# A change to a kernel

A Trainium2 kernel in raw Bass. Each change is traced through the code before it is run; then its result is given, and at the end why.

## The inputs

From the reference program:

~~~python
D_MODEL = 1024
BATCH = 1
SEQ = 512
DEPTH = 2
HEAD_DIM = 64
N_DIFF_HEADS = 6
DIFF_QK_DIM = HEAD_DIM // 2
N_GQA_HEADS = 6
N_GQA_KV_HEADS = 2
GQA_GROUP = N_GQA_HEADS // N_GQA_KV_HEADS
N_MEM_HEADS = 4
N_MEM = 256
GRID_W = 64
Q_BLOCK = 128
ROPE_THETA = 10000.0
NORM_EPS = 1e-6
DIFF_W = N_DIFF_HEADS * HEAD_DIM
GQA_W = N_GQA_HEADS * HEAD_DIM
GQA_KV_W = N_GQA_KV_HEADS * HEAD_DIM
MEM_W = N_MEM_HEADS * HEAD_DIM
D_MIX = DIFF_W + GQA_W + MEM_W
IN_SIZES = [DIFF_W, DIFF_W, DIFF_W, DIFF_W, GQA_W, GQA_KV_W, GQA_KV_W, GQA_W, MEM_W, MEM_W]
D_IN = sum(IN_SIZES)
IN_OFFSETS = [int(v) for v in np.cumsum(IN_SIZES)[:-1]]
N_MIXERS = 4
D_FF = 2816
EPS = 1e-6
S5_GROUP = 16
S5_GROUPS = D_MODEL // S5_GROUP
S5_STATE = 64
DT_MIN = 1e-3
DT_MAX = 1e-1
CONV_W = 31
GM_CHUNK = 128
GM_E = 2 * D_MODEL
GM_HEADS = 8
AT_HEADS = D_MODEL // HEAD_DIM
PATTERNS = ((128, 1), (512, 4), (2048, 16))
N_PATTERNS = len(PATTERNS)
BLOCK = 128
NUM_BUCKETS = 32
MAX_DISTANCE = 2048
def setup_inputs(seed=0):
    out = dict(first_inputs(seed))
    for name, value in second_inputs(seed + 1).items():
        if name != "x":
            out[name + "_2"] = value
    return out
def setup_inputs(seed=0):
    import zlib
    import numpy as np
    out = dict(_drawn_inputs(seed))
    spreads = {}
    factors = {'gqa_q_norm': 8.0,
     'gqa_k_norm': 8.0,
     'mem_norm': 8.0,
     's5_a_re_2': 200.0,
     's5_b_glu_2': 24.809,
     'cv_b_in_2': 8.0,
     'cv_dw_b_2': 6.848,
     'cv_ln_b_2': 8.0,
     'cv_b_out_2': 7.793,
     'diff_lambda': 4.411,
     'diff_subln': 8.0,
     's5_a_im_2': 38.928,
     's5_log_dt_2': 41.472,
     's5_b_re_2': 54.216,
     's5_b_im_2': 53.84,
     's5_c_re_2': 53.992,
     's5_c_im_2': 53.744}
    for name, (base, spread) in spreads.items():
        noise = np.random.default_rng([zlib.crc32(name.encode()), seed]).standard_normal(out[name].shape)
        drawn = base * np.exp(spread * noise) if base else spread * noise
        out[name] = __import__('jax').numpy.asarray(drawn.astype(out[name].dtype))
    for name, factor in factors.items():
        out[name] = (out[name] * factor).astype(out[name].dtype)
    return out
~~~

## The kernel

This version passes the check below. Parts that the changes do not touch are left out, as marked.

~~~python
import math
from contextlib import ExitStack
import numpy as np
import concourse.bass as bass
from concourse import mybir
ALU = mybir.AluOpType
ACT = mybir.ActivationFunctionType
F32 = mybir.dt.float32
F32R = mybir.dt.float32r
AX = mybir.AxisListType.X
P = 128
T = 512
D = 1024
KD = D // P
# ... lines 15 to 17 left out
CONV_W = 31
CONV_PAD = CONV_W - 1
GROUPS, GCH, STATES = 64, 16, 64
CL = 8
# ... lines 22 to 33 left out
LAMBDA0 = [0.8 - 0.6 * math.exp(-0.3 * l) for l in range(2)]
# ... lines 35 to 78 left out
def program(nc, io, stages=FULL):
    ctx = ExitStack()
    with ctx:
        def sb(name, shape, dt=F32, stack=ctx):
            return stack.enter_context(nc.sbuf_tensor(name, shape, dt))
        def sem(name):
            return ctx.enter_context(nc.semaphore(name))
        first_block, cells = block_plan(stages)
        X = sb("X", [P, KD, T])
# ... lines 88 to 91 left out
        rms = sb("rms", [P, T])
# ... lines 93 to 97 left out
        ident = sb("ident", [P, P])
        ones = sb("ones", [P, P])
        eps_c = sb("eps_c", [P, 2])
        vecT = sb("vecT", [P, 256])
        dwT = sb("dwT", [P, CONV_W * KD])
# ... lines 103 to 106 left out
        lamb = sb("lamb", [P, 2, P])
        lamv = sb("lamv", [P, 2, 4])
        nlam = sb("nlam", [P, 2])
        headg = sb("headg", [P, 6])
# ... lines 111 to 122 left out
        work1 = sb("work1", [P, 2, T])
# ... lines 124 to 180 left out
        XN = sb("XN", [P, 4, D], F32, rb)
        vrow = sb("vrow", [P, 4, P], F32, rb)
        lamrow = sb("lamrow", [1, 2, P], F32, rb)
# ... lines 184 to 207 left out
        a_rows = sb("a_rows", [P, 2, P], F32, rb)
        dt_row = sb("dt_row", [1, GROUPS], F32, rb)
# ... lines 210 to 254 left out
        bank = [ctx.enter_context(nc.psum_tensor(f"bank{i}", [P, T], F32)) for i in range(8)]
        stat = bank[7]
        H = T // 2
        HALF = (slice(0, H), slice(H, T))
        raw_in = [sem("raw_in0"), sem("raw_in1")]
        h_done = sem("h_done")
        l_done = sem("l_done")
# ... lines 262 to 273 stand in the diff
        o_even = sem("o_even")
        o_odd = sem("o_odd")
        stored = sem("stored")
        VEC_ROWS = [
            [("pre_norm", 16), ("post_norm", 16), ("mem_norm", 16), ("norm_pre_2", 48), ("s5_d_2", 8),
             ("s5_b_glu_2", 8), ("cv_dw_b_2", 8)],
            [("norm_post_2", 48), ("cv_b_in_2", 16), ("cv_ln_g_2", 8), ("cv_ln_b_2", 8), ("cv_b_out_2", 8)],
        ]
        VEC_ROW1 = sum(r for _, r in VEC_ROWS[1])
        COL = {}
        for n, group in enumerate(VEC_ROWS):
            row = 128 * n
            for name, rows in group:
# ... lines 287 to 293 stand in the diff
            c = COL[name] + KD * n + k
            return vecT[:, c:c + 1]
        ADDS = {
# ... lines 297 to 309 left out
        def ss(s, name):
            if name not in sems:
                sems[name] = sem(f"n_{name}")
            return sems[name]
        def at(s, name, n):
            for x in stages[:stages.index(s)]:
                n += ADDS["all"].get(name, 0) + ADDS[kind(x)].get(name, 0)
            return n
# ... lines 318 to 322 left out
        def split_h(act, b, slot, n, used):
            act.wait_ge(raw_in[slot], (b - slot) * 8 + 16)
            if not isinstance(b, int) or b >= 2:
                act.wait_ge(mm_done, used)
            act.activation(WH[:, slot, 0:n * P], raw[:, slot, 0:n * P], ACT.Copy).then_inc(h_done, 1)
        def split_l(dve, b, slot, n):
            dve.wait_ge(h_done, b + 1)
            dve.tensor_tensor(WL[:, slot, 0:n * P], raw[:, slot, 0:n * P], WH[:, slot, 0:n * P].bitcast(F32),
                              ALU.subtract).then_inc(l_done, 1)
# ... lines 332 to 338 left out
        def half_l(dve, s, b, slot, i):
# ... lines 340 to 343 left out
            dve.tensor_tensor(WL[:, slot, HALF_W[i]], raw[:, slot, HALF_W[i]], WH[:, slot, HALF_W[i]].bitcast(F32),
                              ALU.subtract).then_inc(l_done if i else ss(s, "wpart"), 1)
        def load_block(sp, b, slot, dst, src):
            if not isinstance(b, int) or b >= 2:
                sp.wait_ge(l_done, b - 1)
            sp.dma_start(dst, src).then_inc(raw_in[slot], 16)
# ... lines 350 to 356 left out
        def pe_block256(pe, b, slot, j, mh, ml, n=T, arrive=None, rows=range(KD), middle=None):
            pe.wait_ge(l_done, b + 1)
            for o in range(2):
# ... lines 360 to 364 left out
                for k in range(KD):
                    if arrive is not None and o == 0:
                        pe.wait_ge(ss(*arrive), at(*arrive, k + 1))
                    mm = mm3(pe, acc, (slot, k * 256 + o * P), mh[:, k, 0:n], ml[:, rows[k], 0:n], k == 0, k == KD - 1)
                mm.then_inc(mm_done, 1)
        def before(s):
            n = stages.index(s)
            return stages[n - 1] if n else None
        def after(s):
            n = stages.index(s) + 1
            return stages[n] if n < len(stages) else None
# ... lines 376 to 382 stand in the diff
            x_final(eng, s, 1, KD - 1)
        def lead(act, s, h, k):
            x_final(act, s, h, k)
            act.activation(XH[:, k, HALF[h]], X[:, k, HALF[h]], ACT.Copy, scale=gains(s)[0](k)).then_inc(ss(s, "xh"), 1)
        def square(act, s, h, k):
            if k >= 3:
                act.wait_ge(ss(s, "sq_use"), at(s, "sq_use", KD * h + k - 1))
            dst = ssq[:, HALF[h]] if k == 0 else sq[:, k % 2, HALF[h]]
            act.activation(dst, X[:, k, HALF[h]], ACT.Square).then_inc(ss(s, "sq_in"), 1)
        def square_to(k):
            return ssq[:, :] if k == 0 else sq[:, k % 2, :]
        def low_x(dve, s, h, k):
            dve.wait_ge(ss(s, "xh"), at(s, "xh", KD * h + k + 1))
            dve.scalar_tensor_tensor(XL[:, k, HALF[h]], X[:, k, HALF[h]], gains(s)[0](k),
                                     XH[:, k, HALF[h]].bitcast(F32), ALU.mult, ALU.subtract).then_inc(ss(s, "xl"), 1)
# ... lines 398 to 460 left out
        def yadd_dve(dve, s, h):
# ... lines 462 to 464 left out
            if not ffn:
                dve.tensor_tensor(ssq[:, HALF[h]], ssq[:, HALF[h]], work2[:, 0, HALF[h]], ALU.add)
                dve.drain()
            dve.tensor_tensor(ssq[:, HALF[h]], ssq[:, HALF[h]], (sq if ffn else work2)[:, 1, HALF[h]], ALU.add)\
# ... lines 469 to 472 left out
        def update_dve(dve, s, Y, gain, h, k):
            t = (work1, work2)[k // 2 % 2]
            dve.wait_ge(ss(s, "ybc_ok"), at(s, "ybc_ok", h + 1))
            for i in range(2):
                dve.scalar_tensor_tensor(t[:, i, HALF[h]], Y[:, k + i, HALF[h]], gain(k + i), ybank[h][:, HALF[h]],
                                         ALU.mult, ALU.mult)
            dve.drain()
# ... lines 480 to 497 stand in the diff
            evict(0)
            yrms_act(act, s, 0)
            if nxt_s is None:
# ... lines 501 to 504 left out
            lead(act, nxt_s, 0, 0)
            lead(act, nxt_s, 0, 1)
            split_h(act, b, 0, 16, step - 1)
            for k in range(2, 4):
                lead(act, nxt_s, 0, k)
                square(act, nxt_s, 0, k - 2)
# ... lines 511 to 582 left out
        def in_pair(pe, s, b, j):
            last = before(s)
            halved = last is not None and kind(last) != "ffn"
            def part(h, slot, n0, n1):
                for k in range(n0, n1):
# ... lines 588 to 596 left out
                    for o in range(2):
                        mm = mm3(pe, bank[2 * slot + o][:, HALF[h]], (slot, k * 256 + o * P), XH[:, k, HALF[h]],
                                 XL[:, k, HALF[h]], k == 0, k == KD - 1)
                        if h == 1 and k == KD - 1:
# ... lines 601 to 606 stand in the diff
                ystat_pe(pe, last, 1)
                part(0, 1, 0, 4)
                part(0, 0, 4, 6)
                ybc_pe(pe, last, 1)
# ... lines 611 to 637 left out
        PW_ = P // PH
        NQ = 9 * PH
# ... lines 640 to 646 left out
        def shifted_act(act, s):
            taps = dwT[:, :].rearrange("p (t k) -> p k t", k=KD)
            act.wait_ge(ss(s, "zpad"), 1)
            for ph in range(PH):
                rows = slice(ph * PW_, (ph + 1) * PW_)
# ... lines 652 to 656 left out
        def matrix_pool(pool, s):
# ... lines 658 to 660 left out
            shape = [P, NQ // 2, PW_]
            for m in range(NM):
                n, half = m // 2, m % 2
                w = WT[:, n, 2 * half:2 * half + 2, :].rearrange("p g q -> p (g q)")
                for i in range(4):
                    c = i * (NQ // 2)
                    pool.tensor_tensor(MB[m % SLOTS_M][:, c:c + NQ // 2, :],
                                       w[:, c:c + NQ // 2].unsqueeze(2).to_broadcast(shape),
                                       EYE[:, :].unsqueeze(1).to_broadcast(shape), ALU.mult).then_inc(ss(s, "diag"), 1)
# ... lines 670 to 695 left out
        def tab_sp(sp, s):
            sp.wait_ge(mm_done, first_step[s])
            sp.dma_start(s5cA[:, :], io["s5_c"]).then_inc(ss(s, "tab_c"), 16)
            br, bi = (io[n][0].rearrange("g p h -> p g h") for n in ("s5_b_re_2", "s5_b_im_2"))
            for dst, src in ((B1A[0:64], br), (B1A[64:128], bi), (B2A[0:64], bi), (B2A[64:128], br)):
                sp.dma_start(dst, src).then_inc(ss(s, "b_in"), 16)
# ... lines 702 to 714 left out
        def tab_pool(pool, s):
# ... lines 716 to 720 left out
            pool.tensor_tensor(SNJA, jt[:, 0], jt[:, 1], ALU.subtract).then_inc(ss(s, "phj"), 1)
# ... lines 722 to 744 left out
            pool.nop().then_inc(ss(s, "tab_ok"), 1)
# ... lines 746 to 748 left out
            for k in range(KD):
# ... lines 750 to 754 left out
                pool.tensor_tensor(CSA[:, k % 2, 1], PHA[:, :, :], PHN[:, :, :], ALU.subtract).then_inc(ss(s, "ph"), 1)
# ... lines 756 to 771 left out
        def ffn_pe(pe, s):
            b0, j0, s0 = first_block[s], tiles_before[s], first_step[s]
# ... lines 774 to 810 left out
        def ffn_act(act, s):
            b0, j0, s0 = first_block[s], tiles_before[s], first_step[s]
# ... lines 813 to 817 left out
            def silu(i, o):
# ... lines 819 to 821 left out
                act.activation(work2[:, o, :], work1[:, o, :], ACT.Silu).then_inc(ss(s, "silu"), 1)
            def hidden(i, o):
                act.wait_ge(ss(s, "hid"), at(s, "hid", 2 * i + o + 1))
                act.activation(HH[:, bass.ds(2 * i + o, 1), :], work1[:, o, :], ACT.Copy).then_inc(ss(s, "hh"), 1)
# ... lines 826 to 866 left out
            def square(o, slot):
                act.wait_ge(acc_read, j1 + o + 1)
                if not isinstance(o, int) or o >= 2:
                    act.wait_ge(ss(s, "ysq_use"), at(s, "ysq_use", o - 1))
                dst = sq[:, slot, :] if not isinstance(o, int) else square_to(o)
                act.activation(dst, YA[:, bass.ds(o, 1), :], ACT.Square).then_inc(ss(s, "ysq_in"), 1)
# ... lines 873 to 882 left out
            def sqr(h):
                act.wait_ge(mm_done, s1 + 2 * KD - 2 + 2 * h + 2)
                act.wait_ge(ss(s, "ysq_use"), at(s, "ysq_use", 6))
                act.activation(sq[:, 1, HALF[h]], bank[3 + h][:, HALF[h]], ACT.Square).then_inc(ss(s, "ysq_in"), 1)
            def evict(h):
                act.activation(YA[:, KD - 1, HALF[h]], bank[3 + h][:, HALF[h]], ACT.Copy).then_inc(acc_read, 1)
            turn_act(act, s, sqr, evict, b1 + 2 * KD, s1 + 2 * KD + 2, 4)
        def ffn_dve(dve, s):
            b0, j0, s0 = first_block[s], tiles_before[s], first_step[s]
# ... lines 892 to 896 left out
            def up1(i, o):
                dve.wait_ge(mm_done, s0 + 4 * i + o + 1)
                if not isinstance(i, int) or i >= 1:
                    dve.wait_ge(ss(s, "hl"), at(s, "hl", 2 * i + o - 1))
                dve.tensor_tensor(work1[:, o, :], bank[o][:, :], rstd[:, :], ALU.mult).then_inc(acc_read, 1)
            def up3(i, o):
                dve.wait_ge(mm_done, s0 + 4 * i + 2 + o + 1)
                dve.wait_ge(ss(s, "silu"), at(s, "silu", 2 * i + o + 1))
                dve.tensor_tensor(work1[:, o, :], bank[2 + o][:, :], rstd[:, :], ALU.mult).then_inc(acc_read, 1)
                dve.drain()
                dve.tensor_tensor(work1[:, o, :], work1[:, o, :], work2[:, o, :], ALU.mult).then_inc(ss(s, "hid"), 1)
# ... lines 908 to 982 left out
        def out_act(act, s, b, j, step, Y, bias=None):
# ... lines 984 to 990 left out
            def middle(h):
                act.wait_ge(acc_read, j + 5 + 2 * h)
                act.wait_ge(ss(s, "ysq_use"), at(s, "ysq_use", 4))
                act.activation(sq[:, :, HALF[h]], Y[:, 4:6, HALF[h]], ACT.Square).then_inc(ss(s, "ysq_in"), 1)
            def sqr(h):
# ... lines 996 to 999 left out
                if bias is None:
                    act.activation(work2[:, :, HALF[h]], pairs(acc[:, :]), ACT.Square).then_inc(ss(s, "ysq_in"), 1)
# ... lines 1002 to 1005 left out
            def evict(h):
                acc = bank[2 * h + 1]
                act.wait_ge(acc_read, j + 5 + 2 * h)
                if bias is None:
                    act.activation(Y[:, 6:8, HALF[h]], pairs(acc[:, :]), ACT.Copy).then_inc(acc_read, 1)
# ... lines 1011 to 1015 left out
        def out_dve(dve, s, b, j, step, Y, gain, bias=None, banks=range(4)):
# ... lines 1017 to 1025 left out
            def evict(h):
# ... lines 1027 to 1030 left out
                if bias is None:
                    dve.tensor_copy(Y[:, 4:6, HALF[h]], pairs(acc[:, :])).then_inc(acc_read, 1)
# ... lines 1033 to 1126 left out
        def conv_pe(pe, s):
# ... lines 1128 to 1134 left out
            pe.matmul(stat[:, :], ones[:, :], ssq[:, :], start=True, stop=True).then_inc(ss(s, "cvstat"), 1)
# ... lines 1136 to 1147 left out
        def conv_act(act, s):
            b0, j0, s0 = first_block[s], tiles_before[s], first_step[s]
# ... lines 1150 to 1198 left out
            for k in TILES_D:
                act.wait_ge(ss(s, "z"), at(s, "z", k + 1))
                last = CONV_W - 1
                act.activation(CV[:, k, :], ZP[:, k, last:last + T], ACT.Identity, bias=col("cv_dw_b_2", k),
                               scale=dwT[:, last * KD + k:last * KD + k + 1]).then_inc(ss(s, "cva"), 1)
# ... lines 1204 to 1223 left out
            act.activation(rms[:, :], stat[:, :], ACT.Copy, scale=1.0 / (P * len(FIRST))).then_inc(ss(s, "mu"), 1)
# ... lines 1225 to 1233 left out
            act.activation(work1[:, 1, :], bank[6][:, :], ACT.Square, scale=1.0 / D).then_inc(ss(s, "mu"), 1)
            act.activation(work1[:, 0, :], bank[6][:, :], ACT.Copy, scale=1.0 / D).then_inc(ss(s, "mu"), 1)
# ... lines 1236 to 1238 left out
            act.activation(rms[:, :], work2[:, 0, :], ACT.Exp, scale=-0.5).then_inc(ss(s, "sigma"), 1)
# ... lines 1240 to 1246 left out
        def conv_dve(dve, s):
            b0, j0, s0 = first_block[s], tiles_before[s], first_step[s]
# ... lines 1249 to 1277 left out
            for i in range(4):
                for o in range(2):
                    dve.wait_ge(mm_done, s0 + 4 * i + o + 1)
                    if i >= 1:
                        dve.wait_ge(ss(s, "z"), at(s, "z", 2 * i + o - 1))
                    dve.tensor_tensor(work1[:, o, :], bank[o][:, :], rstd[:, :], ALU.mult).then_inc(acc_read, 1)
# ... lines 1284 to 1286 left out
                for o in range(2):
                    dve.wait_ge(mm_done, s0 + 4 * i + 2 + o + 1)
# ... lines 1289 to 1334 left out
            for k in range(KD):
                if k >= 4:
                    dve.drain()
                dve.tensor_tensor(CV[:, k, :], CV[:, k, :], rms[:, :], ALU.mult).then_inc(ss(s, "nrm"), 1)
# ... lines 1339 to 1370 left out
        def head(h):
# ... lines 1372 to 1375 left out
            if h < 12:
                g = h - 6
                kv, row = g // 3, (g % 2) * 64
# ... lines 1379 to 1429 left out
        def ts(eng, out, in0, a, b, op0, op1=None):
            if op1 is None:
                eng.tensor_scalar(out, in0, a, None, op0)
            else:
                eng.tensor_scalar(out, in0, a, b, op0, op1)
            eng.drain()
        def tt(eng, out, a, b, op):
            eng.tensor_tensor(out, a, b, op)
            eng.drain()
# ... lines 1439 to 1451 stand in the diff
              .then_inc(ss(s, "par_t"), 1)
        def par_exp_act(act, s):
            act.wait_ge(ss(s, "par_t"), at(s, "par_t", 1))
            act.activation(DT, bank[5][:, 128:192], ACT.Exp).then_inc(ss(s, "dt"), 1)
        def par_mag_act(act, s):
            act.wait_ge(ss(s, "m_th"), at(s, "m_th", 1))
            act.activation(EX, M, ACT.Exp).then_inc(ss(s, "ex"), 1)
# ... lines 1459 to 1510 left out
        def par_ratio_dve(dve, s):
# ... lines 1512 to 1517 left out
            tt(dve, FI, FI, T0, ALU.subtract)
            dve.tensor_tensor(FI, FI, T1, ALU.mult).then_inc(ss(s, "frac"), 1)
        def attn_sp(sp, s):
            b0, l = first_block[s], int(s[4])
            wm = io["w_mem_kv"][l].rearrange("(k p) n -> p k n", p=P)
            wi = io["w_in"][l].rearrange("(k p) n -> p k n", p=P)
            def in_block(n):
# ... lines 1525 to 1533 stand in the diff
                in_block(n)
            out_sp(sp, b0 + 14, io["w_out"][l])
        def attn_pool(pool, s):
            l = int(s[4])
            if before(s) is None:
                x_all(pool, s)
            pool.dma_start(MEMN[:, :, :], io["mem"][0].rearrange("(t p) d -> p t d", p=P)).then_inc(ss(s, "mem_in"), 16)
            pool.dma_start(perm[:, :, :], io["perm_c"]).then_inc(ss(s, "mem_in"), 16)
            squares_pool(pool, s)
            pool.wait_ge(mm_done, first_step[s] + 12)
            pool.dma_start(rope[:, :, :], io["rope_c"]).then_inc(ss(s, "rope_in"), 16)
            def low_qk(n):
                x, high, low, _, _ = SPLIT[n]
                pool.wait_ge(ss(s, "qh"), at(s, "qh", n + 1))
                pool.tensor_tensor(low, x, high.bitcast(F32), ALU.subtract).then_inc(ss(s, "ql"), 1)
# ... lines 1549 to 1566 left out
        def attn_pe(pe, s):
            b0, j0, s0 = first_block[s], tiles_before[s], first_step[s]
# ... lines 1569 to 1583 left out
            def value_turn(n):
# ... lines 1585 to 1587 left out
                for t in range(4):
                    mm = pe.transpose(bank[4][:, t * P:(t + 1) * P], PR[:, VALUES[n], t * P:(t + 1) * P], ident[:, :])
                mm.then_inc(ss(s, "v_t"), 1)
            def swap(n):
                j = ROPED[n][0]
                if j >= GQ:
                    pe.wait_ge(ss(s, "gn"), at(s, "gn", j - GQ + 1))
                if n >= 2:
                    pe.wait_ge(ss(s, "roped"), at(s, "roped", n - 1))
# ... lines 1597 to 1602 stand in the diff
            pe_block256(pe, b0 + 2, 0, j0 + 4, XH, XL, middle=lambda: mem_turns(0, 3))
            mem_turns(3, 6)
            pe_block256(pe, b0 + 3, 1, j0 + 6, XH, XL, middle=lambda: mem_turns(6, KD))
            for i in range(2):
                pe_block256(pe, b0 + 4 + i, i, j0 + 8 + 2 * i, MH, ML, NMEM, arrive=(s, "ml") if i == 0 else None)
            if s == stages[0]:
# ... lines 1609 to 1611 left out
            for o in range(2):
                for t in range(2):
                    mm = pe.transpose(bank[4][:, (2 * t + o) * P:(2 * t + o + 1) * P], work2[:, o, t * P:(t + 1) * P],
                                      ident[:, :])
# ... lines 1616 to 1670 left out
            def wait_turned(eng, u):
                if by_dve_to(u):
                    eng.wait_ge(ss(s, "pt_d"), at(s, "pt_d", by_dve_to(u)))
                if by_act_to(u):
                    eng.wait_ge(ss(s, "pt_a"), at(s, "pt_a", by_act_to(u)))
# ... lines 1676 to 1741 left out
        def attn_act(act, s):
            b0, j0, s0 = first_block[s], tiles_before[s], first_step[s]
            l = int(s[4])
# ... lines 1745 to 1751 stand in the diff
            rstd_act(act, s)
            for t in range(2):
                act.wait_ge(ss(s, "mem_in"), at(s, "mem_in", 32))
                act.activation(work1[:, :, :], MEMN[:, t, :].rearrange("p (a n) -> p a n", a=2), ACT.Square,
                               accum_out=stats[:, 0, t:t + 1]).then_inc(ss(s, "msq"), 1)
# ... lines 1757 to 1762 stand in the diff
                act.activation(MH[:, k, :], bank[4 + k % 3][:, 0:NMEM], ACT.Copy, scale=col("mem_norm", k, l))\
                   .then_inc(ss(s, "mh"), 1)
            for k in range(3):
# ... lines 1766 to 1777 left out
            def head_rms(n):
                act.wait_ge(ss(s, "gln"), at(s, "gln", n + 1))
                act.activation(ms_buf(n), ms_buf(n), ACT.Exp, scale=-0.5).then_inc(ss(s, "grms"), 1)
# ... lines 1781 to 1878 left out
            def output_rms():
# ... lines 1880 to 1884 left out
                for n in range(3):
                    act.wait_ge(ss(s, "e"), at(s, "e", NORM_M + n + 1))
                    act.activation(norm_buf(n), norm_buf(n), ACT.Exp, scale=-0.5).then_inc(ss(s, "orms"), 1)
# ... lines 1888 to 1911 left out
            out_act(act, s, b0 + 14, j0 + 28, s0 + 28, YA)
        def attn_dve(dve, s):
            b0, j0, s0 = first_block[s], tiles_before[s], first_step[s]
            l = int(s[4])
            pre, post = gains(s)
            if before(s) is None:
# ... lines 1918 to 1923 stand in the diff
                dve.scalar_tensor_tensor(ML[:, k, :], bank[4 + k % 3][:, 0:NMEM], col("mem_norm", k, l),
                                         MH[:, k, :].bitcast(F32), ALU.mult, ALU.subtract).then_inc(ss(s, "ml"), 1)
            def evict(n, tiles=(0, 1)):
                for o in tiles:
                    j = BLOCKS[n][o]
                    dve.wait_ge(mm_done, s0 + acc_of(j) + 1)
# ... lines 1930 to 1935 left out
            def low_w(n):
                split_l(dve, b0 + n, n % 2, 16)
            evict(0)
            evict(1)
            dve.wait_ge(ss(s, "mrms"), at(s, "mrms", 1))
            dve.reciprocal(stats[:, 2, 0:2], stats[:, 1, 0:2])
            dve.drain()
# ... lines 1943 to 1948 stand in the diff
            evict(2)
            low_w(4)
            for k in range(3, KD):
# ... lines 1952 to 1954 left out
            for i in range(2):
                for o in range(2):
                    dve.wait_ge(mm_done, s0 + 8 + 2 * i + o + 1)
# ... lines 1958 to 1965 left out
            def turn(n):
# ... lines 1967 to 1973 left out
                dve.tensor_tensor(PR[:, j, :], PR[:, j, :], work1[:, n % 2, :], ALU.add).then_inc(ss(s, "roped"), 1)
# ... lines 1975 to 2004 left out
            dve.nop().then_inc(ss(s, "ready"), 1)
# ... lines 2006 to 2032 left out
            def outputs(h):
                row = (h % 2) * 64
# ... lines 2035 to 2049 left out
            def mix_low(k):
                j = GATES[k]
                dve.wait_ge(ss(s, "mixh"), at(s, "mixh", k + 1))
                dve.tensor_tensor(rest(j), PR[:, j, :], rest(k).bitcast(F32), ALU.subtract).then_inc(ss(s, "mixl"), 1)
# ... lines 2054 to 2089 left out
        def s5_sp(sp, s):
# ... lines 2091 to 2098 left out
            sp.dma_start(s5c[:, :], io["s5_c"]).then_inc(ss(s, "tab_in"), 16)
# ... lines 2100 to 2161 left out
        def s5_pe(pe, s):
            b0, j0, s0 = first_block[s], tiles_before[s], first_step[s]
# ... lines 2164 to 2262 left out
        def s5_act(act, s):
            b0, j0, s0 = first_block[s], tiles_before[s], first_step[s]
# ... lines 2265 to 2288 left out
            def rows(k):
# ... lines 2290 to 2333 left out
            for i in range(4):
                for o in (2 * i, 2 * i + 1):
                    act.wait_ge(mm_done, s0 + 8 + o + 1)
# ... lines 2337 to 2345 left out
        def s5_dve(dve, s):
            b0, j0, s0 = first_block[s], tiles_before[s], first_step[s]
# ... lines 2348 to 2353 left out
            def u_tile(o):
                def steps(x):
                    return x.rearrange("p (c t) -> p c t", t=CL)
                dve.wait_ge(mm_done, s0 + o + 1)
# ... lines 2358 to 2372 left out
            def matrices(k, halves=(0, 1)):
                for a in halves:
# ... lines 2375 to 2377 left out
                    shape = [P, 4, CL, GCH]
# ... lines 2379 to 2388 left out
                if a == 1:
                    dve.nop().then_inc(ss(s, "wt"), 1)
# ... lines 2391 to 2406 left out
            for k in range(KD):
# ... lines 2408 to 2435 left out
                dve.tensor_tensor(x[:, :, 1:NC], x[:, :, 1:NC], xs, ALU.subtract).then_inc(ss(s, "x"), 1)
# ... lines 2437 to 2446 left out
            for i in range(4):
                for o in (2 * i, 2 * i + 1):
                    dve.wait_ge(acc_read, j0 + 8 + o + 1)
                    dve.tensor_tensor(UN[:, o, :], UN[:, o, :], work1[:, o % 2, :], ALU.mult).then_inc(ss(s, "zz"), 1)
# ... lines 2451 to 2456 left out
        def s5_pool(pool, s):
# ... lines 2458 to 2461 left out
            def outmat(k):
                if k >= 2:
                    pool.wait_ge(ss(s, "ydone"), at(s, "ydone", k - 1))
                for a in range(2):
                    g = k * GS + 4 * a
                    shape = [P, 4, CL, GCH]
                    er, ei = (x[:, 0:CL, g:g + 4].rearrange("p j g -> p g j").unsqueeze(3).to_broadcast(shape)
                              for x in (CSJ, SNJ))
                    c1, c2 = (x[:, g:g + 4, :].unsqueeze(2).to_broadcast(shape) for x in (C1, C2))
# ... lines 2471 to 2476 left out
                pool.nop().then_inc(ss(s, "g1"), 1)
# ... lines 2478 to 2489 left out
                 "conv": (conv_sp, conv_pe, conv_act, conv_dve, conv_pool)}
        block = ctx.enter_context(nc.Block())
        x_rows = io["x"][0].rearrange("(t p) d -> p t d", p=P)
# ... lines 2493 to 2517 stand in the diff
                sp.wait_ge(o_even, t + 1)
                sp.wait_ge(o_odd, t + 1)
                sp.dma_start(out_rows[:, t, :], XN[:, t, :]).then_inc(stored, 16)
            sp.wait_ge(stored, 64)
        @block.gpsimd
        def _(pool):
            pool.memset(ident[:, :], 0.0).then_inc(ident_0, 1)
            pool.memset(ones[:, :], 1.0)
# ... lines 2526 to 2528 left out
            pool.affine_select(out=ident[:, :], in_=ident[:, :], compare_op=ALU.not_equal, fill=1.0, base=0,
                               pattern=[[-1, P]], channel_multiplier=1)
            pool.drain()
            pool.nop().then_inc(ident_ok, 1)
            for s in stages:
                STAGE[kind(s)][4](pool, s)
# ... lines 2535 to 2555 stand in the diff
            for n in range(2 * 4):
                t, c = n // 2, n % 2
                if n >= 4:
                    pe.wait_ge((o_even, o_odd)[n % 2], n // 2 - 1)
                for k in range(4 * c, 4 * c + 4):
                    x_final(pe, None, t // 2, k)
                    mm = pe.transpose(bank[n % 4][:, (k % 4) * P:(k % 4 + 1) * P], X[:, k, t * P:(t + 1) * P], ident[:, :])
# ... lines 2563 to 2572 stand in the diff
                act.wait_ge(o_tr, n + 1)
# ... lines 2574 to 2614 stand in the diff
                dve.wait_ge(o_tr, n + 1)
                dve.tensor_copy(XN[:, n // 2, 0:4 * P], bank[n % 4][:, :]).then_inc(o_even, 1)
INS = ["x", "mem", "pre_norm", "w_in", "diff_lambda", "diff_subln", "gqa_q_norm", "gqa_k_norm", "mem_norm", "w_mem_kv",
       "w_out", "post_norm", "norm_pre_2", "norm_post_2", "ffn_w1_2", "ffn_w3_2", "ffn_w2_2", "s5_w_in_2", "s5_a_re_2",
       "s5_a_im_2", "s5_log_dt_2", "s5_b_re_2", "s5_b_im_2", "s5_c_re_2", "s5_c_im_2", "s5_d_2", "s5_w_glu_2",
       "s5_b_glu_2", "s5_w_out_2", "cv_w_in_2", "cv_b_in_2", "cv_dw_2", "cv_dw_b_2", "cv_ln_g_2", "cv_ln_b_2",
       "cv_w_out_2", "cv_b_out_2"]
def kernel(**inputs):
# ... lines 2623 to 2625 left out
    arrays, io = {}, {}
    given = {name: np.ascontiguousarray(inputs[name]) for name in INS}
    given.update(shape_tables())
    for name, a in given.items():
        arrays[f"in_{name}_dram"] = a
        io[name] = nc.dram_tensor(f"in_{name}_dram", a.shape, mybir.dt.from_np(a.dtype), kind="ExternalInput").ap()
    io["out"] = nc.dram_tensor("out_dram", (1, T, D), F32, kind="ExternalOutput").ap()
# ... lines 2633 to 2635 left out
~~~

## The check

Each version is built for the chip and then run in the instruction-level simulator with its race detector on. The run must end, and the outputs must be finite and agree with the reference within bounds. A version can fail by a data race, a semaphore race, a deadlock, NaN or inf, wrong values, a read of memory that it has not written, or a refusal by the build. The simulator fills memory that was never written with NaN and refuses most reads of bytes that still belong to an earlier tile. The race detector takes semaphore waits and drains, with what follows from them, as order. Queue order serves between TensorE's matmuls and transposes, except in the row-tile case below; on another engine it does not order a compute instruction's write after an earlier compute instruction's read, whatever the distance. It also counts as data races, when nothing orders them, two engines on one PSUM bank and 32-partition quadrant, reads included; two matmuls from different row tiles of one tiling mode into one bank and quadrant; and two Pool instructions in which different Q7 cores both read or both write the same 16 partitions, the cores being counted from each operand's start partition. A wait on an engine's compute instruction covers its earlier compute instructions. Most reads of SBUF or PSUM bytes last written under another tensor's name are refused, padding included.

## Change 1, to the kernel above

~~~diff
--- before.py
+++ after.py
@@ -262,12 +262,13 @@
         mm_done = sem("mm_done")
         acc_read = sem("acc_read")
         lam_exp = sem("lam_exp")
-        vec_in = sem("vec_in")
+        first_in = sem("first_in")
         vec_t = sem("vec_t")
         vec_ok = sem("vec_ok")
         ident_0 = sem("ident_0")
         ident_ok = sem("ident_ok")
         xn_in = sem("xn_in")
+        later_in = sem("later_in")
         x_tr = sem("x_tr")
         x_ok = sem("x_ok")
         o_tr = sem("o_tr")
@@ -287,7 +288,8 @@
                 COL[name] = row
                 row += rows
         HEAD_ROWS = [("diff_subln", VEC_ROW1), ("gqa_q_norm", VEC_ROW1 + 2), ("gqa_k_norm", VEC_ROW1 + 4)]
-        VEC_DMAS = sum(len(g) for g in VEC_ROWS) + 2 + 6 + 1
+        FIRST_DMAS = 1 + len(VEC_ROWS[0])
+        LATER_DMAS = len(VEC_ROWS[1]) + 2 + 6 + 1 + 5
         DW_ROWS = CONV_W * KD // 2
         VEC_N = [sum(r for _, r in VEC_ROWS[0]), VEC_ROW1 + 6]
         def col(name, k, n=0):
@@ -376,7 +378,7 @@
         def x_final(eng, s, h, k):
             last = before(s) if s else stages[-1]
             if last is None:
-                eng.wait_ge(x_ok, k + 1)
+                eng.wait_ge(x_ok, 4 * h + k // 2 + 1)
             else:
                 eng.wait_ge(ss(last, "xn"), at(last, "xn", KD * h + k + 1))
         def x_all(eng, s):
@@ -480,18 +482,112 @@
             for i in range(2):
                 dve.tensor_tensor(X[:, k + i, HALF[h]], X[:, k + i, HALF[h]], t[:, i, HALF[h]], ALU.add)\
                    .then_inc(ss(s, "xn"), 1)
+        def x_turn_pe(pe, h):
+            if h == 1:
+                pe.wait_ge(xn_in, 16)
+            for i in range(4):
+                n = 4 * h + i
+                if n >= 2:
+                    pe.wait_ge(x_ok, n - 1)
+                for k in range(2):
+                    for t in range(2):
+                        mm = pe.transpose(bank[4 + n % 2][:, k * H + t * P:k * H + (t + 1) * P],
+                                          XN[:, 2 * h + t, (2 * i + k) * P:(2 * i + k + 1) * P], ident[:, :])
+                mm.then_inc(x_tr, 1)
+        def x_copy_dve(dve, h):
+            for i in range(4):
+                n = 4 * h + i
+                dve.wait_ge(x_tr, n + 1)
+                dve.tensor_copy(X[:, 2 * i:2 * i + 2, HALF[h]], bank[4 + n % 2][:, :].rearrange("p (k t) -> p k t", k=2))\
+                   .then_inc(x_ok, 1)
         def first_dve(dve, s, b):
-            for h in range(2):
-                for k in range(KD):
-                    low_x(dve, s, h, k)
+            for k in range(6):
+                low_x(dve, s, 0, k)
+            split_l(dve, b, 0, 16)
+            low_x(dve, s, 0, 6)
+            low_x(dve, s, 0, 7)
             split_l(dve, b + 1, 1, 16)
+            x_copy_dve(dve, 1)
+            for k in range(KD):
+                low_x(dve, s, 1, k)
+        def vector_rows(eng, n, done):
+            at = 0
+            for name, rows in VEC_ROWS[n]:
+                src = io[name]
+                if len(src.shape) == 3:
+                    src = src.rearrange("l n (k q) -> (l n k) q", q=P)
+                else:
+                    src = src.rearrange("l (k q) -> (l k) q", q=P)
+                eng.dma_start(vrow[at:at + rows, n, :], src).then_inc(done, 16)
+                at += rows
+        def first_loads_sp(sp):
+            sp.dma_start(XN[:, 2:4, :], x_rows[:, 2:4, :]).then_inc(xn_in, 16)
+            vector_rows(sp, 1, later_in)
+            for name, row in HEAD_ROWS:
+                for h in range(2):
+                    sp.dma_start(vrow[row:row + 2, 1, 64 * h:64 * h + 64], io[name]).then_inc(later_in, 16)
+            sp.dma_start(lamrow[0:1, :, :], io["diff_lambda"].rearrange("(o l) a d -> o l (a d)", o=1))\
+              .then_inc(later_in, 16)
+            dw = io["cv_dw_2"].rearrange("l j (k q) -> (l j k) q", q=P)
+            for n in range(2):
+                sp.dma_start(vrow[0:DW_ROWS, 2 + n, :], dw[n * DW_ROWS:(n + 1) * DW_ROWS, :]).then_inc(later_in, 16)
+            par_sp(sp)
         def lead_act(act, s):
-            for h in range(2):
-                for k in range(KD):
-                    lead(act, s, h, k)
-                    if k:
-                        square(act, s, h, k - 1)
-                square(act, s, h, KD - 1)
+            act.wait_ge(vec_ok, 1)
+            for k in range(6):
+                lead(act, s, 0, k)
+            split_h(act, first_block[s], 0, 16, 0)
+            lead(act, s, 0, 6)
+            lead(act, s, 0, 7)
+            split_h(act, first_block[s] + 1, 1, 16, 0)
+            for k in range(5):
+                square(act, s, 0, k)
+            for k in range(KD):
+                lead(act, s, 1, k)
+                square(act, s, *((0, k + 5) if k < 3 else (1, k - 3)))
+            for k in range(5, KD):
+                square(act, s, 1, k)
+        def vectors_pe(pe):
+            pe.wait_ge(later_in, 16 * LATER_DMAS)
+            r = VEC_N[1]
+            pe.transpose(bank[4][:, 0:r], vrow[0:r, 1, :], ident[0:r, 0:r])
+            for n in range(2):
+                pe.transpose(bank[4][:, (n + 1) * P:(n + 1) * P + DW_ROWS], vrow[0:DW_ROWS, 2 + n, :],
+                             ident[0:DW_ROWS, 0:DW_ROWS])
+            pe.matmul(bank[5][:, 0:2 * P], ones[0:1, :], lamrow[0:1, :, :], start=True, stop=True).then_inc(vec_t, 1)
+        def vectors_dve(dve):
+            dve.wait_ge(vec_t, 2)
+            dve.tensor_copy(vecT[:, 128:128 + VEC_N[1]], bank[4][:, 0:VEC_N[1]])
+            for n in range(2):
+                dve.tensor_copy(dwT[:, n * DW_ROWS:(n + 1) * DW_ROWS], bank[4][:, (n + 1) * P:(n + 1) * P + DW_ROWS])
+            dve.tensor_copy(lamb[:, :, :], bank[5][:, 0:2 * P].rearrange("p (l n) -> p l n", l=2))
+            dve.drain()
+            for n in (0, 2, 3, 5):
+                g = vecT[:, COL["norm_post_2"] + KD * n:COL["norm_post_2"] + KD * (n + 1)]
+                dve.tensor_scalar(g, g, 0.5, None, ALU.mult)
+            for l in range(2):
+                for i in range(2):
+                    dve.tensor_tensor(work1[:, 0, 64 * l + 32 * i:64 * l + 32 * i + 32], lamb[:, l, 64 * i:64 * i + 32],
+                                      lamb[:, l, 64 * i + 32:64 * i + 64], ALU.mult)
+            dve.drain()
+            dve.tensor_reduce(lamv[:, :, 0:2], work1[:, 0, 0:P].rearrange("p (l i d) -> p l i d", l=2, i=2), AX, ALU.add)
+            c1 = 128 + VEC_ROW1
+            dve.tensor_copy(headg[:, :], vecT[:, c1:c1 + 6])
+            dve.drain()
+            for l in range(2):
+                dve.tensor_scalar(headg[:, l:l + 1], headg[:, l:l + 1], 1.0 - LAMBDA0[l], None, ALU.mult)
+            dve.tensor_scalar(headg[:, 2:4], headg[:, 2:4], 0.125, None, ALU.mult)
+            dve.drain()
+            dve.nop().then_inc(vec_ok, 1)
+        def lambda_act(act):
+            act.wait_ge(vec_ok, 2)
+            act.activation(lamv[:, :, 2:4], lamv[:, :, 0:2], ACT.Exp).then_inc(lam_exp, 1)
+        def lambda_dve(dve):
+            dve.wait_ge(lam_exp, 1)
+            dve.tensor_tensor(nlam[:, :], lamv[:, :, 3], lamv[:, :, 2], ALU.subtract)
+            dve.drain()
+            for l in range(2):
+                dve.tensor_scalar(nlam[:, l:l + 1], nlam[:, l:l + 1], -LAMBDA0[l], None, ALU.add)
         def turn_act(act, s, sqr, evict, b, step, n1, middle=None):
             nxt_s = after(s)
             sqr(0)
@@ -601,6 +697,7 @@
                             mm.then_inc(mm_done, 1)
             if last is None:
                 part(0, 0, 0, KD)
+                x_turn_pe(pe, 1)
                 part(0, 1, 0, KD)
             elif kind(last) == "ffn":
                 part(0, 0, 0, 4)
@@ -1439,13 +1536,12 @@
         def stt(eng, out, a, c, b, op0, op1):
             eng.scalar_tensor_tensor(out, a, c, b, op0, op1)
             eng.drain()
-        def par_sp(sp, s):
+        def par_sp(sp):
             for i, n in enumerate(("s5_a_re_2", "s5_a_im_2")):
                 for h in range(2):
-                    sp.dma_start(a_rows[0:GROUPS, i, 64 * h:64 * h + 64], io[n][0]).then_inc(ss(s, "par_in"), 16)
-            sp.dma_start(dt_row[:, :], io["s5_log_dt_2"]).then_inc(ss(s, "par_in"), 16)
+                    sp.dma_start(a_rows[0:GROUPS, i, 64 * h:64 * h + 64], io[n][0]).then_inc(later_in, 16)
+            sp.dma_start(dt_row[:, :], io["s5_log_dt_2"]).then_inc(later_in, 16)
         def par_pe(pe, s):
-            pe.wait_ge(ss(s, "par_in"), at(s, "par_in", 16 * 5))
             for i in range(2):
                 pe.transpose(bank[5][:, 64 * i:64 * i + 64], a_rows[0:GROUPS, i, :], ident[0:GROUPS, 0:GROUPS])
             pe.matmul(bank[5][:, 128:192], ones[0:1, :], dt_row[:, :], start=True, stop=True)\
@@ -1525,9 +1621,9 @@
                 a = BLOCKS[n][0] * P
                 load_block(sp, b0 + n + (2 if n >= 4 else 0), n % 2, raw3(n % 2, KD), wi[:, :, a:a + 2 * P])
             for n in range(4):
+                if s == stages[0] and n == 2:
+                    first_loads_sp(sp)
                 in_block(n)
-            if s == stages[0]:
-                par_sp(sp, s)
             for q in range(2):
                 load_block(sp, b0 + 4 + q, q, raw3(q, KD), wm[:, :, q * 256:(q + 1) * 256])
             for n in range(4, 12):
@@ -1597,6 +1693,8 @@
                 pe.matmul(bank[6 + n % 2][:, :], perm[:, 0, :], PR[:, j, :], start=True, stop=True)\
                   .then_inc(ss(s, "swapped"), 1)
             in_pair(pe, s, b0, j0)
+            if s == stages[0]:
+                vectors_pe(pe)
             def mem_turns(n0, n1):
                 for k in range(n0, n1):
                     mem_turn(k)
@@ -1745,7 +1843,6 @@
             def ahead(n):
                 split_h(act, b0 + n, n % 2, 16, s0 + 2 * n - 2)
             if before(s) is None:
-                split_h(act, b0 + 1, 1, 16, s0)
                 lead_act(act, s)
             stat_act(act, s)
             ahead(2)
@@ -1757,6 +1854,8 @@
                 act.wait_ge(ss(s, "msq"), at(s, "msq", t + 1))
             act.activation(stats[:, 1, 0:2], stats[:, 0, 0:2], ACT.Sqrt, bias=eps_c[:, 0:1], scale=1.0 / D)\
                .then_inc(ss(s, "mrms"), 1)
+            if s == stages[0]:
+                lambda_act(act)
             ahead(3)
             def mem_high(k):
                 act.wait_ge(ss(s, "mem_t"), at(s, "mem_t", k + 1))
@@ -1918,6 +2017,8 @@
                 first_dve(dve, s, b0)
             stat_dve(dve, s)
             split_l(dve, b0 + 2, 0, 16)
+            if s == stages[0]:
+                vectors_dve(dve)
             rstd_wait(dve, s)
             def low_mem(k):
                 dve.wait_ge(ss(s, "mh"), at(s, "mh", k + 1))
@@ -1943,6 +2044,8 @@
             for t in range(2):
                 dve.tensor_scalar(MEMN[:, t, :], MEMN[:, t, :], stats[:, 2, t:t + 1], None, ALU.mult)\
                    .then_inc(ss(s, "mem_n"), 1)
+            if s == stages[0]:
+                lambda_dve(dve)
             low_w(3)
             for k in range(3):
                 low_mem(k)
@@ -2493,25 +2596,7 @@
         out_rows = io["out"][0].rearrange("(t p) d -> p t d", p=P)
         @block.sync
         def _(sp):
-            sp.dma_start(XN[:, :, :], x_rows).then_inc(xn_in, 16)
-            for n, group in enumerate(VEC_ROWS):
-                at = 0
-                for name, rows in group:
-                    src = io[name]
-                    if len(src.shape) == 3:
-                        src = src.rearrange("l n (k q) -> (l n k) q", q=P)
-                    else:
-                        src = src.rearrange("l (k q) -> (l k) q", q=P)
-                    sp.dma_start(vrow[at:at + rows, n, :], src).then_inc(vec_in, 16)
-                    at += rows
-            for name, row in HEAD_ROWS:
-                for h in range(2):
-                    sp.dma_start(vrow[row:row + 2, 1, 64 * h:64 * h + 64], io[name]).then_inc(vec_in, 16)
-            sp.dma_start(lamrow[0:1, :, :], io["diff_lambda"].rearrange("(o l) a d -> o l (a d)", o=1))\
-              .then_inc(vec_in, 16)
-            dw = io["cv_dw_2"].rearrange("l j (k q) -> (l j k) q", q=P)
-            for n in range(2):
-                sp.dma_start(vrow[0:DW_ROWS, 2 + n, :], dw[n * DW_ROWS:(n + 1) * DW_ROWS, :]).then_inc(vec_in, 16)
+            sp.dma_start(XN[:, 0:2, :], x_rows[:, 0:2, :]).then_inc(first_in, 16)
             for s in stages:
                 STAGE[kind(s)][0](sp, s)
             for t in range(4):
@@ -2535,21 +2620,10 @@
         @block.tensor
         def _(pe):
             pe.wait_ge(ident_ok, 1)
-            pe.wait_ge(vec_in, 16 * VEC_DMAS)
-            for n in range(2):
-                r = VEC_N[n]
-                pe.transpose(bank[n][:, 0:r], vrow[0:r, n, :], ident[0:r, 0:r]).then_inc(vec_t, 1)
-            for n in range(2):
-                pe.transpose(bank[6 + n][:, 0:DW_ROWS], vrow[0:DW_ROWS, 2 + n, :], ident[0:DW_ROWS, 0:DW_ROWS])\
-                  .then_inc(vec_t, 1)
-            pe.matmul(bank[5][:, 0:2 * P], ones[0:1, :], lamrow[0:1, :, :], start=True, stop=True).then_inc(vec_t, 1)
-            pe.wait_ge(xn_in, 16)
-            for k in range(KD):
-                if k >= 3:
-                    pe.wait_ge(x_ok, k - 2)
-                for t in range(4):
-                    mm = pe.transpose(bank[2 + k % 3][:, t * P:(t + 1) * P], XN[:, t, k * P:(k + 1) * P], ident[:, :])
-                mm.then_inc(x_tr, 1)
+            pe.wait_ge(first_in, 16 * FIRST_DMAS)
+            r = VEC_N[0]
+            pe.transpose(bank[7][:, 0:r], vrow[0:r, 0, :], ident[0:r, 0:r]).then_inc(vec_t, 1)
+            x_turn_pe(pe, 0)
             for s in stages:
                 STAGE[kind(s)][1](pe, s)
             pe.wait_ge(acc_read, n_tiles)
@@ -2563,10 +2637,8 @@
                 mm.then_inc(o_tr, 1)
         @block.scalar
         def _(act):
+            vector_rows(act, 0, first_in)
             act.wait_ge(ident_ok, 1)
-            act.wait_ge(vec_ok, 2)
-            act.activation(lamv[:, :, 2:4], lamv[:, :, 0:2], ACT.Exp).then_inc(lam_exp, 1)
-            split_h(act, 0, 0, cells[0], 0)
             for s in stages:
                 STAGE[kind(s)][2](act, s)
             for n in range(1, 8, 2):
@@ -2574,41 +2646,9 @@
                 act.activation(XN[:, n // 2, 4 * P:], bank[n % 4][:, :], ACT.Copy).then_inc(o_odd, 1)
         @block.vector
         def _(dve):
-            for n in range(2):
-                dve.wait_ge(vec_t, n + 1)
-                dve.tensor_copy(vecT[:, 128 * n:128 * n + VEC_N[n]], bank[n][:, 0:VEC_N[n]])
-            for n in range(2):
-                dve.wait_ge(vec_t, 3 + n)
-                dve.tensor_copy(dwT[:, n * DW_ROWS:(n + 1) * DW_ROWS], bank[6 + n][:, 0:DW_ROWS])
-            dve.wait_ge(vec_t, 5)
-            dve.tensor_copy(lamb[:, :, :], bank[5][:, 0:2 * P].rearrange("p (l n) -> p l n", l=2))
-            dve.drain()
-            for n in (0, 2, 3, 5):
-                g = vecT[:, COL["norm_post_2"] + KD * n:COL["norm_post_2"] + KD * (n + 1)]
-                dve.tensor_scalar(g, g, 0.5, None, ALU.mult)
-            for l in range(2):
-                for i in range(2):
-                    dve.tensor_tensor(work1[:, 0, 64 * l + 32 * i:64 * l + 32 * i + 32], lamb[:, l, 64 * i:64 * i + 32],
-                                      lamb[:, l, 64 * i + 32:64 * i + 64], ALU.mult)
-            dve.drain()
-            dve.tensor_reduce(lamv[:, :, 0:2], work1[:, 0, 0:P].rearrange("p (l i d) -> p l i d", l=2, i=2), AX, ALU.add)
-            c1 = 128 + VEC_ROW1
-            dve.tensor_copy(headg[:, :], vecT[:, c1:c1 + 6])
-            dve.drain()
-            for l in range(2):
-                dve.tensor_scalar(headg[:, l:l + 1], headg[:, l:l + 1], 1.0 - LAMBDA0[l], None, ALU.mult)
-            dve.tensor_scalar(headg[:, 2:4], headg[:, 2:4], 0.125, None, ALU.mult)
-            dve.drain()
-            dve.nop().then_inc(vec_ok, 2)
-            dve.wait_ge(lam_exp, 1)
-            dve.tensor_tensor(nlam[:, :], lamv[:, :, 3], lamv[:, :, 2], ALU.subtract)
-            dve.drain()
-            for l in range(2):
-                dve.tensor_scalar(nlam[:, l:l + 1], nlam[:, l:l + 1], -LAMBDA0[l], None, ALU.add)
-            for k in range(KD):
-                dve.wait_ge(x_tr, k + 1)
-                dve.tensor_copy(X[:, k, :], bank[2 + k % 3][:, :]).then_inc(x_ok, 1)
-            split_l(dve, 0, 0, cells[0])
+            dve.wait_ge(vec_t, 1)
+            dve.tensor_copy(vecT[:, 0:VEC_N[0]], bank[7][:, 0:VEC_N[0]]).then_inc(vec_ok, 1)
+            x_copy_dve(dve, 0)
             for s in stages:
                 STAGE[kind(s)][3](dve, s)
             for n in range(0, 8, 2):
~~~

### Trace

1. The hunks, in order.
- Semaphores: `vec_in` goes, `first_in` and `later_in` come.
- Counts: `FIRST_DMAS` and `LATER_DMAS` replace `VEC_DMAS`.
- `x_final`: now waits `x_ok` at `4 * h + k // 2 + 1`.
- New `x_turn_pe` and `x_copy_dve` (banks 4 and 5, `XN`, `X`, `x_tr`, `x_ok`). `first_dve` and `lead_act` are reordered.
- New `vector_rows`, `first_loads_sp` (`XN`, `vrow`, `lamrow`, `a_rows`, `dt_row`), `vectors_pe` (banks 4 and 5), `vectors_dve` (`vecT`, `dwT`, `lamb`, `work1`, `lamv`, `headg`), `lambda_act`, `lambda_dve`.
- `in_pair`: `x_turn_pe(pe, 1)` between two parts.
- `par_sp` counts on `later_in`; `par_pe` loses its wait.
- `attn_sp`: `first_loads_sp` before block 2.
- `attn_pe`, `attn_act`, `attn_dve`: calls to the vector and lambda helpers.
- The five engine prologues shrink; the ACT queue now issues the first vector rows.

2. Do the DMA counts match? `VEC_ROWS[0]` has 7 groups, plus one `XN` load: 8, and `FIRST_DMAS` is 1 + 7. Later: 5 groups, 6 head loads, 1 `lamrow`, 2 `dw`, 5 in `par_sp` give 19, and `LATER_DMAS` is 5 + 2 + 6 + 1 + 5 = 19. PE waits for the full total each time, so mixing queues on `first_in` leaves no partial count to mislead. The Trainium skill's DMA page says only the full increment shows that data has landed; these waits use the full sum. `xn_in` has one DMA and a wait at 16.

3. Does the X turn hold? Trip n = 0 writes bank 4 at columns 0, 128, 256 and 384 from token tiles 0 and 1, feature tiles 0 and 1. DVE copies it as `(k t)` with k = 2, 256 columns each, into `X[:, 0:2, HALF[0]]`. Trip n = 2 reuses bank 4 after `x_ok` 1. Trip n = 4 waits `x_ok` 3, which is the copy of n = 2. Trip n = 7 waits 6, the copy of n = 5. The total is 8, and `x_final` at h = 1, k = 7 asks for 4 + 3 + 1 = 8. `x_all` asks for the same 8, which closes the index question.

4. Can the reordered start deadlock? ACT: `vec_ok` 1 comes from DVE's first copy, then leads 0 to 5 need `x_ok` 1 to 3, then `split_h` 0, leads 6 and 7, `split_h` 1. DVE: `x_copy_dve(dve, 0)`, six `low_x`, `split_l` 0, two `low_x`, `split_l` 1, then `x_copy_dve(dve, 1)`, which needs `x_tr` 5. PE reaches that after `part(0, 0, 0, KD)`, which the first-half splits and `l_done` 1 feed. ACT's `square` at k = 3 waits for `sq_use`, which Pool gives only after `x_all`, so after `x_ok` 8. That chain runs through PE and DVE and needs no ACT square, since ACT's leads and both splits are already issued. SP issues blocks 0 and 1 before `first_loads_sp`, and block 2 waits `l_done` 1. No cycle appears.

5. Is the order of squares kept? During h = 1 leads the expression `(0, k + 5) if k < 3 else (1, k - 3)` gives (0,5), (0,6), (0,7), (1,0) to (1,4), then (1,5) to (1,7). With (0,0) to (0,4) before, that is 16 squares in the old order, so the thresholds on `sq_use` still fit.

6. Banks. Bank 7 holds the first vector transpose; DVE's copy raises `vec_ok` 1, and ACT waits for it before any lead or square, so a statistic built from squares comes later. `vectors_pe` rewrites banks 4 and 5 after `in_pair`; DVE's copies of n = 6 and 7 raise `x_ok` 7 and 8, and the second-half operands come through ACT leads that waited for them. Later, `mem_turns` reuse banks 4 and 5. The scaling that raises `mem_n` stands behind `vectors_dve` on DVE; the wait inside `mem_turn` is left out.

7. Overlays. `vrow` and `lamrow` are now written and read later, and `a_rows` is loaded earlier, without waiting for X. Whether other tensors share their bytes is in the left-out lines 184 to 207, so nothing is concluded.

8. `work1` is moved from the prologue into the stage. `vectors_dve` waits `vec_t` 2, then writes `work1[:, 0, 64 * l + 32 * i:...]`, drains, and reads `work1[:, 0, 0:P]` in `tensor_reduce`. What does ACT do with that buffer? In `attn_act`, right after `stat_act`, `ahead(2)` and `rstd_act`, it runs `act.activation(work1[:, :, :], MEMN[:, t, :]...` for t = 0 and 1, writing all of `work1`, both slots. Its own wait there is `mem_in` 32, from Pool's two DMAs.

9. Does anything order these two? The DVE sequence is `stat_dve`, `split_l(dve, b0 + 2, 0, 16)`, `vectors_dve`, `rstd_wait`. Between the products and the end of `vectors_dve` the only increment is `dve.nop().then_inc(vec_ok, 1)`, reaching 2. ACT waits for that only in `lambda_act`, which stands after both squares and after the `mrms` activation. `ahead(2)` waits `raw_in` and `mm_done`, the latter raised by PE matmuls of `in_pair`, before `vectors_pe`.

10. Could the left-out helper bodies give the order? `stat_act` and `rstd_act` are not printed. An edge would have to leave DVE after `vectors_dve`. After it comes `rstd_wait`, which by its name waits for the result that `rstd_act` makes; a wait in `rstd_act` on DVE work behind that would be a cycle. PE's next steps give nothing either: they come after `vectors_pe`, while the `mm_done` that ACT waits for in `ahead(2)` is raised in `in_pair`, before it. The reverse order is absent too: `vectors_dve` waits only for `vec_t` 2, and PE raises that after `later_in` and `in_pair`, not after `msq`. So ACT's square and DVE's products meet in `work1[:, 0, 0:128]` unordered. In the old code the DVE products came in the prologue, and `vec_ok` 2 was awaited by ACT before any stage ran; that wait is now behind the squares. The Trainium skill's overview says engines run in parallel and are ordered only by semaphores.

11. The remaining places. `lambda_act` waits `vec_ok` 2 and reads `lamv`, drained by DVE; `lambda_dve` waits `lam_exp`. `par_pe` loses its own wait, but PE already passed `later_in` at its total in `vectors_pe`. New operands are fp32 copies and transposes of forms already used. No other fault is certain.

12. Weighing. The unordered pair on `work1` follows from printed lines on every schedule, as it needs no timing luck for the detector to miss an edge. If it happened to land badly, `lamv` would also be wrong in value, but the race is reported first. The overlay question in step 7 stays open and ranks below. The forecast is a data race between ACT's memory squares and DVE's lambda products in `work1`.

Verdict before the run: it fails with a data race (chance of passing: 12 in 100).

### Result

The version failed with a data race.

~~~text
RaceCondition: Single-core race (core 0)
WRITE(work1) without proper synchronization with prior op WRITE(work1) which is Activation instruction #46, but this WRITE is only synchronized with Activation instructions through #43.
Prior Instruction I-13307 : ACT Activation wait:S[n_mem_in]>=32 out=[dt.float32@work1_set:[[1024, 128], [1, 1024]], dt.float32@stats_set+1:[[32, 128], [1, 1]]] in=[dt.float32@MEMN_set+1024:[[2048, 128], [1, 1024]], 0, 1, 0] func=ActivationFunctionType.Square  update:S[n_msq]++1
Current Instruction I-16766 : DVE TensorTensor out=[dt.float32@work1_set:[[1024, 128], [1, 32]]] in=[dt.float32@lamb_set:[[256, 128], [1, 32]], dt.float32@lamb_set+32:[[256, 128], [1, 32]]] op=AluOpType.mult 
~~~

## Trying a fix

Steps 8 to 10 found this fault. I-13307 is the ACT memory square for `t` = 1 (`MEMN_set+1024`), and I-16766 is the first DVE lambda product, from `lamb_set` and `lamb_set+32`. DVE is ordered only through ACT #43, not #46. Products formed inside `lamb` need no shared buffer and no added wait.

~~~diff
--- before.py
+++ after.py
@@ -568,8 +568,8 @@
             for l in range(2):
                 for i in range(2):
-                    dve.tensor_tensor(work1[:, 0, 64 * l + 32 * i:64 * l + 32 * i + 32], lamb[:, l, 64 * i:64 * i + 32],
+                    dve.tensor_tensor(lamb[:, l, 64 * i:64 * i + 32], lamb[:, l, 64 * i:64 * i + 32],
                                       lamb[:, l, 64 * i + 32:64 * i + 64], ALU.mult)
             dve.drain()
-            dve.tensor_reduce(lamv[:, :, 0:2], work1[:, 0, 0:P].rearrange("p (l i d) -> p l i d", l=2, i=2), AX, ALU.add)
+            dve.tensor_reduce(lamv[:, :, 0:2], lamb[:, :, :].rearrange("p l (i d) -> p l i d", i=2)[:, :, :, 0:32], AX, ALU.add)
             c1 = 128 + VEC_ROW1
             dve.tensor_copy(headg[:, :], vecT[:, c1:c1 + 6])
~~~

`vectors_dve` no longer touches `work1`, so the pair is gone. The copy into `lamb` is drained before the products and the products before the reduce; each product overwrites only its own first input, and the reduce takes those 32 columns of each 64. No count or wait changes. The risks are a left-out reader of the raw `lamb` and a second ordering fault in the moved helpers, such as an overlay read later than this point. A pass is likelier than not. Chance of passing: 77 in 100.

The patched version passed the check.

The pass confirms that forming the products inside `lamb` removes the conflict and that no further fault shows in the simulator; the patched version was not run on a chip. It cures the fault: the two engines no longer share those bytes, and no wait is added. It gives up the raw values in the first 32 columns of each 64 in `lamb`, and leaves the moved helpers where the change put them, with only the product and reduce lines rewritten. No printed line repeats the slip.

## Why change 1 failed

The deciding rule comes from the Trainium skill's overview: engines run in parallel, ordered only by semaphores. Before the change the products ran in the DVE prologue, and ACT waited for `vec_ok` 2 before any stage, so the wait stood ahead of every square.

A chip can be harmed: a square landing between the products and the reduce corrupts `lamv`, hence `nlam`. How often that would happen on a chip was not measured.

The trace in hindsight. Steps 8 to 10 decided it: shared `work1`, then no edge in either direction. The reported pair is that one.

Step 1 is false: "The five engine prologues shrink". The diff edits four, those of sync, tensor, scalar and vector; the gpsimd prologue has no hunk. Step 7 is too broad on `vrow`: its slot 0 is still loaded and transposed in the prologue, by `vector_rows(act, 0, first_in)` and the transpose into `bank[7]`; only slots 1 to 3 move later.

Step 10 leaned on a name ("by its name waits") for `rstd_wait`, and on unprinted `stat_act` and `rstd_act`; the message confirms that they gave no edge to the square it names. Step 4 took the source of `sq_use` from unprinted `squares_pool`. The patched version's pass settles that start order, the overlays left open in step 7 and the forecast's worry about a left-out reader of the raw `lamb`, in the simulator only.

To carry over. When a block is moved from a prologue into a stage, list its scratch buffers and check each against what other engines read or write there in that stage, and whether the semaphore wait that used to separate them has moved behind those accesses.
